# A change to a kernel

A Trainium2 kernel in raw Bass. Each change is traced through the code before it is run; then its result is given, and at the end why.

## The inputs

From the reference program:

~~~python
D_MODEL = 1024
BATCH = 1
SEQ = 256
DEPTH = 2
N_Q_HEADS = 8
N_KV_HEADS = 2
HEAD_DIM = 64
Q_GROUP = N_Q_HEADS // N_KV_HEADS
WINDOW = 128
BLOCK = 128
ROPE_THETA = 500000.0
ROT_DIM = HEAD_DIM // 4
ATTN_WIDTH = N_Q_HEADS * HEAD_DIM
KV_WIDTH = N_KV_HEADS * HEAD_DIM
NEG_INF = -1e30
CONV_WIDTH = D_MODEL // 2
CONV_K = 3
SSM_WIDTH = D_MODEL // 2
SSM_GROUP = 16
SSM_GROUPS = SSM_WIDTH // SSM_GROUP
SSM_STATE = 64
DT_MIN = 1e-3
DT_MAX = 1e-1
N_BRANCH = 3
GATE_WIDTH = N_BRANCH * D_MODEL
FFN_HIDDEN = -(-8 * D_MODEL // (3 * 256)) * 256
NORM_EPS = 1e-6
IN_SIZES = (ATTN_WIDTH, KV_WIDTH, KV_WIDTH, CONV_WIDTH, CONV_WIDTH, CONV_WIDTH, SSM_WIDTH, GATE_WIDTH)
IN_COLS = sum(IN_SIZES)
IN_SPLITS = tuple(int(v) for v in np.cumsum(IN_SIZES)[:-1])
EPS = 1e-6
CHUNK = 128
RET_HEADS = 4
RET_DK = 256
RET_DV = 512
RET_QK = RET_HEADS * RET_DK
RET_V = RET_HEADS * RET_DV
ROPE_BASE = 10000.0
SSD_INNER = 2 * D_MODEL
SSD_HEADDIM = 64
SSD_GROUPS = 4
SSD_STATE = 128
def setup_inputs(seed=0):
    out = dict(first_inputs(seed))
    for name, value in second_inputs(seed + 1).items():
        if name != "x":
            out[name + "_2"] = value
    return out
def setup_inputs(seed=0):
    import zlib
    import numpy as np
    out = dict(_drawn_inputs(seed))
    spreads = {}
    factors = {'b_gate': 5.222,
     'attn_sinks': 2.931,
     'ssm_a_re': 8.0,
     'ssm_b_re': 3.067,
     'ssm_b_im': 3.123,
     'ssm_c_re': 3.103,
     'ssm_c_im': 3.126,
     'conv_b_2': 2.879,
     'd_skip_2': 5.741,
     'ssd_norm_w_2': 3.835,
     'norm_ffn_w_2': 2.796,
     'final_norm_w_2': 2.89}
    for name, (base, spread) in spreads.items():
        noise = np.random.default_rng([zlib.crc32(name.encode()), seed]).standard_normal(out[name].shape)
        drawn = base * np.exp(spread * noise) if base else spread * noise
        out[name] = __import__('jax').numpy.asarray(drawn.astype(out[name].dtype))
    for name, factor in factors.items():
        out[name] = (out[name] * factor).astype(out[name].dtype)
    return out
~~~

## The kernel

This version passes the check below. Parts that the changes do not touch are left out, as marked.

~~~python
from contextlib import ExitStack
import concourse.bass as bass
from concourse import mybir
ALU = mybir.AluOpType
ACT = mybir.ActivationFunctionType
AX_X = mybir.AxisListType.X
F32 = mybir.dt.float32
F32R = mybir.dt.float32r
BF16 = mybir.dt.bfloat16
P = 128
T = 256
D = 1024
KD = D // P
DEPTH = 2
# ... lines 15 to 22 left out
HEADS, KV_HEADS, HD = 8, 2, 64
# ... lines 24 to 27 left out
STEP = 4
CH = T // STEP
PAIRS = 16
PC = 32
# ... lines 32 to 42 left out
SH, SP_, SG = 32, 64, 4
NI = 16
XB = 24
TRI = 3 * P
# ... lines 47 to 61 left out
P2_N = _at
# ... lines 63 to 165 left out
        49: (("pv", 4), ("pv", 5), ("pt", 6), ("pt_copy", 6), ("pt", 7), ("pt_copy", 7), ("pv_lo", 2),
            ("pv_copy", 2)),
        50: (("pv_lo", 3), ("pv", 6), ("pv", 7), ("pv_copy", 3)),
    },
)
# ... lines 171 to 207 stand in the diff
    40: (("pair_y", 15), ("ys", 15), ("z_sq", 12), ("z_mul", 15)),
    41: (("z_norm", 4), ("z_low", 3), ("z_cast", 4), ("z_norm", 5), ("z_low", 4), ("z_norm", 6), ("z_sq", 13),
        ("z_sq", 14)),
    42: (("z_sq", 15), ("z_cast", 5), ("z_low", 5), ("z_cast", 6), ("z_norm", 7), ("z_low", 6), ("z_norm", 8),
        ("z_cast", 7), ("z_low", 7), ("z_cast", 8), ("z_low", 8)),
    43: (("z_a", 3), ("z_m", 3), ("z_ms", 3), ("z_norm", 9), ("z_norm", 10)),
    44: (("z_ln", 3), ("z_nt", 3), ("z_cast", 9), ("z_low", 9), ("z_cast", 10), ("z_norm", 11), ("z_low", 10)),
    45: (("z_norm", 12), ("z_cast", 11), ("z_low", 11), ("z_cast", 12), ("z_low", 12), ("z_norm", 13),
        ("z_norm", 14)),
    46: (("z_cast", 13), ("z_low", 13), ("z_norm", 15)),
# ... lines 218 to 220 left out
    after = {0: ("mean",), 1: ("roots",), 2: ("tok",), 3: ("h", 0), 4: ("h", 1), 5: ("h", 2), 6: ("h", 3), 7: ("lows",),
             8: ("plain",), 9: ("moved",), 10: ("dt",), 11: ("dt_copy",), 12: ("dt_rows",), 13: ("softplus",)}
# ... lines 223 to 260 left out
P_N = max(P1_N, P2_N)
C1_FIRST = C1["rope_c"][0]
def hybrid_kernel(nc, weights, x_t, p_d, c1_d, c2_d, decay_d, out_t):
    with ExitStack() as ctx:
        top = [16512]
        def place(name, shape, dtype=F32, at=None, lead=0):
            n = 4
            for v in shape[1:]:
                n *= v
            n += 4 * lead
            if at is None:
                at = top[0]
                top[0] += -(-n // 32) * 32
            assert at + n <= nc.sbuf_usable_end, (name, at + n)
            if lead:
                flat = nc.alloc_sbuf_tensor_at(name, [shape[0], n // 4], dtype, offset=at)
                return flat[:, lead:].rearrange("p (a b) -> p a b", a=shape[1])
            return nc.alloc_sbuf_tensor_at(name, shape, dtype, offset=at)
        w_raw = place("w_raw", [P, RING, SLAB])
        gain2 = place("gain2", [P, KD])
        rtok = place("rtok", [P, 2])
        w_hi = place("w_hi", [P, RING, SLAB], F32R, lead=4)
        w_lo = place("w_lo", [P, RING, SLAB], F32R, lead=4)
        x_at = top[0]
        x_all = place("x_all", [P, 1, KD + KD * T], at=x_at - 32, lead=4)
        gain1, x = x_all[:, 0, 0:KD], x_all[:, 0, KD:].rearrange("p (k t) -> p k t", k=KD)
        h_hi = place("h_hi", [P, KD, T], F32R, x_at + 4 * KD * T, lead=4)
        top[0] += 4 * (2 * KD * T + 8)
        h_lo = place("h_lo", [P, KD, T], F32R, lead=4)
        work_at = top[0]
        work = place("work", [P, KD, T])
        norm_at = top[0]
        root = place("root", [P, T])
        rinv = place("rinv", [P, T])
# ... lines 295 to 301 stand in the diff
        p1 = place("p1", [P, P_N])
        fac = place("fac", [P, 2 * STEP, PAIRS])
        arena = top[0]
        def in_arena(name, at, shape, dtype=F32, lead=0):
            return place(name, shape, dtype, arena + at, lead)
# ... lines 307 to 315 left out
        u = in_arena("u", 24576, [P, N1, STEP, CH])
        qk = in_arena("qk", 28672, [P, 5, T])
        vrow = in_arena("vrow", 33792, [P, 2, P])
        prob = in_arena("prob", 34816, [P, HEADS, TRI])
# ... lines 320 to 325 left out
        probt = in_arena("probt", 88064, [P, 2, TRI])
# ... lines 327 to 344 left out
        ce = [in_arena("ce_re", 47104, [P, PAIRS, STEP, PC]), in_arena("ce_im", 75776, [P, PAIRS, STEP, PC])]
        u4 = place("u4", [P, N1, 4, CH + 1], at=work_at)
# ... lines 347 to 351 left out
        soft = place("soft", [P, 10, 2, HEADS], at=work_at + 4160)
        qt = in_arena("qt", 0, [P, 2 * RH, T])
        kt = in_arena("kt", 8192, [P, 2 * RH, T])
        vr = in_arena("vr", 16384, [P, 2, NI * P])
        r_hi = in_arena("r_hi", 0, [P, NI, T], F32R)
        r_lo = in_arena("r_lo", 16384, [P, NI, T], F32R)
# ... lines 358 to 360 left out
        rp = in_arena("rp", 32768, [P, 2, TRI])
        rdec = in_arena("rdec", 35840, [P, RH, TRI])
        lseg = in_arena("lseg", 38912, [P, 2, 2, TRI])
        xs = in_arena("xs", 45056, [P, NI, T])
        xdt = in_arena("xdt", 61440, [P, 2, NI * P])
        sq2 = in_arena("sq2", 61440, [P, 4, T])
        sqz = in_arena("sqz", 33792, [P, 4, T])
        s_hi = in_arena("s_hi", 61440, [P, NI, T], F32R)
        yr = in_arena("yr", 77824, [P, NI, T])
# ... lines 370 to 378 stand in the diff
        sg = in_arena("sg", 107520, [P, 2, T])
        pr = in_arena("pr", 109568, [P, 2, T])
        dts = place("dts", [P, 12, 2, SH], at=norm_at)
        bc = place("bc", [P, 2, SG, T], at=work_at)
        c2 = place("c2", [P, C2_N], at=c1_at + 4 * C1["rope_c"][0])
        p2 = p1
        cbm = place("cbm", [P, SG, TRI], at=p_at + 4 * P2_N)
        assert P2_N + SG * TRI <= P1_N and C2_N <= C1_N - C1["rope_c"][0]
        def par1(name, a=0, b=None):
            lo, hi = P1[name]
            return p1[:, lo + a:hi if b is None else lo + b]
        def par2(name, a=0, b=None):
            lo, hi = P2[name]
            return p2[:, lo + a:hi if b is None else lo + b]
        def con1(name):
            return c1[:, C1[name][0]:C1[name][1]]
# ... lines 395 to 397 left out
        mid = [ctx.enter_context(nc.psum_tensor(f"mid{i}", [P, 512], F32)) for i in range(4)]
        def sem(name):
            return ctx.enter_context(nc.semaphore(name))
# ... lines 401 to 403 left out
        used = sem("used")
# ... lines 405 to 424 left out
        rootb_ok = sem("rootb_ok")
        v_normb = sem("v_normb")
        pe_tok = sem("pe_tok")
        a_tok = sem("a_tok")
# ... lines 429 to 435 stand in the diff
        sq_ok = sem("sq_ok")
        mean_ok = sem("mean_ok")
        log_ok = sem("log_ok")
        root_ok = sem("root_ok")
# ... lines 440 to 504 left out
        v_qk = sem("v_qk")
        a_dt = sem("a_dt")
        v_dt = sem("v_dt")
        pe_dt = sem("pe_dt")
        pe_xt = sem("pe_xt")
# ... lines 510 to 516 stand in the diff
        pe_y2 = sem("pe_y2")
        v_ys = sem("v_ys")
        v_flo = sem("v_flo")
        v_gr = sem("v_gr")
        a_rhi = sem("a_rhi")
# ... lines 522 to 535 left out
        class Layer:
            def __init__(self, second, n):
                self.n = n
                self.slab = n * S2 + DEPTH * S1 if second else n * S1
                self.four = n * (T2 // 4) + DEPTH * (T1 // 4) if second else n * (T1 // 4)
# ... lines 541 to 620 left out
        def _(pe):
            mm = nc.tensor.matmul
            def mean(at, which):
                pe.wait_ge(sum_ok, at.norm + which + 1)
                mm(mid[0][:, 0:T], con1("ones_d"), work[:, 2, :], start=True, stop=True).then_inc(mean_ok, 1)
            def last_mean(part):
# ... lines 627 to 629 left out
                else:
                    pe.wait_ge(sq_ok, Final.norm * KD + KD)
                    mm(mid[0][:, 0:T], con1("ones_d"), work[:, KD - 1, :], start=False, stop=True).then_inc(mean_ok, 1)
# ... lines 633 to 636 left out
            def gained_mean():
                pe.wait_ge(sumb_ok, 1)
                mm(mid[1][:, 0:T], con1("ones_d"), sqm[:, 2, :], start=True, stop=True).then_inc(meanb_ok, 1)
# ... lines 640 to 786 left out
            def s5_lag(at):
# ... lines 788 to 790 left out
                for pair in range(PAIRS):
                    for i in range(1, STEP):
                        dst = mid[0][PC * i:PC * i + PC, pair * PC:(pair + 1) * PC]
                        mm(dst, bs[0][:, pair, i, :], cab[:, 0, pair, :], start=True, stop=False, tile_position=(0, PC * i))
                        last = mm(dst, bs[1][:, pair, i, :], cab[:, 1, pair, :], start=False, stop=True,
                                  tile_position=(0, PC * i))
                last.then_inc(pe_lag, 1)
            def s5_in(at, j):
# ... lines 799 to 804 left out
                for part in range(2):
                    for blk in range(N1):
                        cols = slice((part * N1 + blk) * CH, (part * N1 + blk + 1) * CH)
                        for c in range(4):
                            rows = slice(PC * c, PC * c + PC)
                            last = mm(mid[q][rows, cols], bt[:, part, 4 * blk + q, rows], u4[:, blk, q, 0:CH], start=True, stop=True,
                                      tile_position=(0, PC * c))
                last.then_inc(pe_bu, 1)
            def s5_out(at):
# ... lines 814 to 817 left out
                for blk in range(N1):
                    for j in range(STEP):
                        for q in range(4):
                            pair = blk * 4 + q
                            at_col = (blk % 2) * T + j * CH
                            dst = mid[2 + blk // 2][PC * q:PC * q + PC, at_col:at_col + CH]
                            if j:
                                mm(dst, lag[:, pair, j - 1, :], u4[:, blk, q, 1:CH + 1], start=True, stop=False,
                                   tile_position=(0, PC * q))
# ... lines 827 to 843 left out
                    last = nc.tensor.transpose(mid[1][:, r * P:(r + 1) * P], vt[:, r * P:(r + 1) * P], con1("ident"))
                last.then_inc(pe_v, 1)
            def scores(at, h):
# ... lines 847 to 851 left out
                rows = slice(HD * g, HD * g + HD)
                dst = mid[SCORE_BANKS[h % 3]]
                mm(dst[:, 0:P], qk[rows, a, 0:P], qk[rows, 4, 0:P], start=True, stop=True)
                mm(dst[:, P:TRI], qk[rows, a, P:T], qk[rows, 4, :], start=True, stop=True).then_inc(pe_s, 1)
# ... lines 856 to 863 left out
                    last = nc.tensor.transpose(mid[1 + h % 2][:, j * P:(j + 1) * P], prob[:, h, j * P:(j + 1) * P], con1("ident"))
                last.then_inc(pe_t, 1)
            def values(at, h):
# ... lines 867 to 872 left out
                rows = slice(HD * g, HD * g + HD)
                mm(mid[0][rows, 0:T], vrow[:, 0, rows], probt[:, h % 2, 0:T], start=True, stop=False,
                   tile_position=(0, HD * g))
                mm(mid[0][rows, P:T], vrow[:, 1, rows], probt[:, h % 2, T:TRI], start=False, stop=True,
                   tile_position=(0, HD * g)).then_inc(pe_pv, 1)
# ... lines 878 to 962 left out
            def ret_mean(at, h):
# ... lines 964 to 966 left out
                mm(mid[3][:, 0:T], con1("ones_i"), sq2[:, 0, :], start=True, stop=True).then_inc(pe_rm, 1)
            def dt(at):
                pe.wait_ge(v_dt, at.n * 4 + 1)
# ... lines 970 to 972 left out
                for j in range(2):
                    for c in range(4):
                        rows = slice(SH * c, SH * c + SH)
                        last = mm(mid[1][rows, 0:T], w[:, 2 * c + j, :], work[:, 2 * c + j, :], start=j == 0, stop=j == 1,
                                  tile_position=(0, SH * c))
                last.then_inc(pe_dt, 1)
            def dt_rows(at):
                pe.wait_ge(a_dt, at.n * 4 + 1)
                for r in range(2):
                    last = mm(mid[0][:, r * SH:(r + 1) * SH], dth[:, r * P:(r + 1) * P], pick[:, :], start=True, stop=True)
                last.then_inc(pe_dt, 1)
            def dt_sums(at):
                pe.wait_ge(consts2, 16)
                pe.wait_ge(v_dt, at.n * 4 + 3)
                pe.wait_ge(a_yr, at.n * 16 + 16)
                tri = con2("tri")
                la = dts[:, 8, :, :]
                a0 = 2 * SH
# ... lines 991 to 1002 stand in the diff
                    pe.wait_ge(v_xdt, at.n * 8 + (m - 1))
                elif m == 1:
                    pe.wait_ge(v_rp, at.n * 4 + 4)
                for b in range(2):
                    for r in range(2):
                        c = (2 * b + r) * P
                        last = nc.tensor.transpose(mid[1 + m % 2][:, c:c + P], xs[:, 2 * m + b, r * P:(r + 1) * P],
                                                   con1("ident"))
                last.then_inc(pe_xt, 1)
            def c_times_b(at, g):
                if g == 0:
                    pe.wait_ge(consts2, 16)
                    pe.wait_ge(a_xs, at.n * XB + XB)
                    pe.wait_ge(v_dt, at.n * 4 + 4)
                else:
# ... lines 1018 to 1035 stand in the diff
                    pe.wait_ge(v_ys, at.n * 16 + (b - 1))
                if b % 2 and means_ahead(b):
                    pe.wait_ge(v_zm, at.n * 4 + means_ahead(b))
                dst = mid[2 + b % 2]
                for n in range(2):
                    h = 2 * b + n
                    rows = slice(SP_ * n, SP_ * n + SP_)
                    mm(dst[rows, 0:T], xdt[:, 0, h * SP_:(h + 1) * SP_], mt[:, n, 0:T], start=True, stop=False,
                       tile_position=(0, SP_ * n))
                    last = mm(dst[rows, P:T], xdt[:, 1, h * SP_:(h + 1) * SP_], mt[:, n, T:TRI],
                              start=False, stop=True, tile_position=(0, SP_ * n))
                last.then_inc(pe_y2, 1)
            def ssd_mean(at, g):
                pe.wait_ge(p_zsum, at.n * 4 + (g + 1))
                pe.wait_ge(v_ys, at.n * 16 + values_ahead(g))
                mm(mid[3][:, 0:T], con1("ones_i"), zq[:, :], start=True, stop=True).then_inc(pe_zm, 1)
            def second_slab(at, i):
# ... lines 1053 to 1056 left out
                elif i < SO_S:
# ... lines 1058 to 1060 left out
                    elif part == 1:
                        slabs_long(at, i, RO_T + 2 * n + 1, 2, NI, r_hi, r_lo,
                                   (lambda k: pe.wait_ge(v_flo, at.n * NI + (k + 1))) if n == 0 else None)
                elif i < SO_S + KD:
                    slab_k8(at, i, SO_T + i - SO_S)
                elif i < WO_S:
                    n, part = (i - SO_S - KD) // 2, (i - SO_S) % 2
                    if part == 0:
                        slabs_long(at, i, SO_T + KD + n, 2, NI, s_hi, s_lo,
                                   (lambda k: pe.wait_ge(v_slo, at.n * NI + (Z_ORDER.index(k) + 1))) if n == 0 else None)
# ... lines 1071 to 1078 left out
            for n in range(DEPTH):
                at = Layer(True, n)
                for task in tasks2():
# ... lines 1082 to 1097 left out
                    elif task[0] == "dt_rows":
                        dt_rows(at)
                    elif task[0] == "dt_sums":
                        dt_sums(at)
                    elif task[0] == "xdt":
# ... lines 1103 to 1110 stand in the diff
                        ssd_mean(at, task[1])
                ffn(at, True)
            last_mean(1)
        def wait_x(eng, at, second, which, b):
            if which == 1:
# ... lines 1116 to 1118 left out
        def next_gain(at):
            return gain2 if at.split + 1 == DEPTH else (p1[:, 0:KD] if at.split + 1 < 2 * DEPTH else None)
        @block.scalar
        def _(act):
            def split(at, i):
# ... lines 1124 to 1126 left out
                nc.scalar.copy(w_hi[:, slot, :], w_raw[:, slot, :]).then_inc(hi_done, 1)
# ... lines 1128 to 1133 left out
            def gained(at, second, b):
                gain = (par2 if second else par1)("g_ffn", b, b + 1)
                wait_x(act, at, second, 1, b)
                nc.scalar.activation(g_hi[:, b, :], x[:, b, :], ACT.Identity, scale=gain).then_inc(gain_hi, 1)
            def ln_exp():
                nc.scalar.preload_act_table_set("natural_log_exp_and_others")
            def roots_of(at, which):
                act.wait_ge(mean_ok, at.norm + (which + 1))
                nc.scalar.activation(root[:, :], mid[0][:, 0:T], ACT.Ln, bias=EPS).then_inc(log_ok, 1)
                act.wait_ge(log_ok, at.norm + (which + 1))
                nc.scalar.activation(rinv[:, :], root[:, :], ACT.Exp, scale=-0.5).then_inc(root_ok, 1)
            def middle_roots(at):
# ... lines 1146 to 1148 left out
                nc.scalar.activation(rinv[:, :], root[:, :], ACT.Exp, scale=-0.5).then_inc(root_ok, 1)
            def plain_roots():
                act.wait_ge(meanb_ok, 1)
                nc.scalar.activation(root[:, :], mid[0][:, 0:T], ACT.Ln, bias=EPS).then_inc(logb_ok, 1)
                act.wait_ge(logb_ok, 1)
                nc.scalar.activation(r1[:, :], root[:, :], ACT.Exp, scale=-0.5).then_inc(rootb_ok, 1)
            def cast_h(at, j):
                act.wait_ge(hf_ok, at.split * 4 + (j + 1))
                nc.scalar.copy(h_hi[:, 2 * j:2 * j + 2, :], work[:, 2 * j:2 * j + 2, :]).then_inc(hhi_ok, 1)
            def raw(gain, b):
                nc.scalar.activation(g_hi[:, b, :], x[:, b, :], ACT.Identity, scale=gain[:, b:b + 1]).then_inc(start_hi, 1)
            def residual(at, second, b):
# ... lines 1161 to 1165 left out
                if at.split + 1 == 2 * DEPTH:
                    nc.scalar.activation(xg[:, b, :], x[:, b, :], ACT.Identity, scale=con1("g_final")[:, b:b + 1]).then_inc(xg_ok, 1)
                if at.split + 1 == DEPTH:
                    nc.scalar.activation(sqm[:, b, :], x[:, b, :], ACT.Square, scale=con1("g_mid")[:, b:b + 1]).then_inc(sqm_ok, 1)
            def ffn(at, second):
# ... lines 1171 to 1178 left out
                def pair(now, first):
# ... lines 1180 to 1213 left out
            def prep_c(at):
# ... lines 1215 to 1218 left out
                nc.scalar.activation(tiny[:, 27, :], tiny[:, 6, :], ACT.Sin, bias=HALF_PI).then_inc(a_prep, 1)
# ... lines 1220 to 1232 left out
            def turned_copy(at, g):
                part, first = g // 4, 4 * (g % 4)
                act.wait_ge(pe_tr, at.n * 8 + (g + 1))
                nc.scalar.copy(bt[:, part, first:first + 4, :].rearrange("p a s -> p (a s)"), mid[g % 4][:, :]).then_inc(a_bt, 1)
            def lag_copy(at, j):
                act.wait_ge(v_lag, at.n + 1)
                for i in range(j + 1):
                    row = STEP - 1 - (j - i)
# ... lines 1241 to 1251 left out
            def gelu(at):
                nc.scalar.preload_act_table(ACT.Gelu_apprx_tanh)
                for blk in range(N1):
# ... lines 1255 to 1258 left out
                    nc.scalar.copy(ys_hi[:, blk, :], ysg[:, blk, :]).then_inc(a_yshi, 1)
                nc.scalar.preload_act_table(ACT.Sigmoid)
            def probs(at, h):
# ... lines 1262 to 1264 left out
                nc.scalar.copy(probt[:, h % 2, :], mid[1 + h % 2][:, 0:TRI]).then_inc(a_pt, 1)
            def attended(at, a):
                act.wait_ge(pe_pv, at.n * 8 + (2 * a + 2))
                nc.scalar.copy(o_hi[:, a, :], mid[0][:, 0:T]).then_inc(a_ohi, 1)
            def glu_high(at, n):
                act.wait_ge(v_yv, at.n * 2 + (n + 1))
                nc.scalar.copy(yv_hi[:, 2 * n:2 * n + 2, :], yv[:, 2 * n:2 * n + 2, :]).then_inc(a_yvhi, 1)
            def mixed_high(at, n):
                act.wait_ge(v_mg, at.n * 4 + (n + 1))
                nc.scalar.copy(h_hi[:, 2 * n:2 * n + 2, :], work[:, 2 * n:2 * n + 2, :]).then_inc(a_mhi, 1)
            def first_slab(at, i):
# ... lines 1276 to 1287 left out
                elif i < G0:
# ... lines 1289 to 1293 left out
                    if part == 2:
                        wait_out(act, at, i)
                        nc.scalar.copy(cv_hi[:, b, :], cy[:, b % 2, :]).then_inc(a_chi, 1)
# ... lines 1297 to 1317 left out
            for b in range(KD // 2):
                nc.scalar.activation(xd[:, b, :], x[:, b, :], ACT.Identity, scale=gain1[:, b:b + 1]).then_inc(a_xd, 1)
            prep_c(start)
            ln_exp()
            def cast_x(j):
# ... lines 1323 to 1326 left out
                nc.scalar.copy(g_hi[:, 2 * j:2 * j + 2, :], xd[:, 2 * j:2 * j + 2, :]).then_inc(start_hi, 2)
# ... lines 1328 to 1340 left out
            for n in range(DEPTH):
                at = Layer(False, n)
                for task in tasks1(n):
# ... lines 1344 to 1357 left out
                    elif task[0] == "vt_copy":
                        act.wait_ge(pe_v, n + 1)
                        nc.scalar.copy(vrow[:, :, :], mid[1][:, 0:T]).then_inc(a_v, 1)
# ... lines 1361 to 1369 left out
            def values(at, c):
# ... lines 1371 to 1373 left out
                for r in range(2):
                    b = 2 * (c % 2) + r
                    nc.scalar.activation(vr[:, r, c * VCOLS:(c + 1) * VCOLS], acc[b][:, :], ACT.Identity,
                                         scale=rtok[:, r:r + 1]).then_inc(out[b], 2)
# ... lines 1378 to 1381 left out
            def ret_out(at, h):
                act.wait_ge(pe_ry, at.n * 4 + (h + 1))
                for e in range(2):
                    nc.scalar.copy(yr[:, 4 * h + 2 * e:4 * h + 2 * e + 2, :], mid[e][:, :]).then_inc(a_yr, 1)
                    nc.scalar.activation(sq2[:, 2 * e:2 * e + 2, :], mid[e][:, :], ACT.Square).then_inc(a_yr, 1)
            def z_roots(at, g):
# ... lines 1388 to 1390 left out
                nc.scalar.activation(rr[:, g, :], rr[:, g, :], ACT.Exp, scale=-0.5).then_inc(a_zroot, 1)
            def roots(at, lo, hi):
                which = 0 if lo == 0 else 1
                ln_exp()
                act.wait_ge(v_rm, at.n * 4 + hi)
                nc.scalar.activation(rr[:, lo:hi, :], ms[:, lo:hi, :], ACT.Ln).then_inc(a_log2, 1)
                act.wait_ge(a_log2, at.n * 2 + (which + 1))
                nc.scalar.activation(rr[:, lo:hi, :], rr[:, lo:hi, :], ACT.Exp, scale=-0.5).then_inc(a_root2, 1)
            def dt_copy(at):
                act.wait_ge(pe_dt, at.n * 3 + 1)
                nc.scalar.copy(dth[:, :], mid[1][:, 0:T]).then_inc(a_dt, 1)
            def dt(at):
                act.wait_ge(v_dt, at.n * 4 + 2)
                nc.scalar.activation(dts[:, 2, :, :], dts[:, 1, :, :], ACT.Exp, scale=-1.0).then_inc(a_dt, 1)
                nc.scalar.activation(dts[:, 7, 0, :], par2("a_log"), ACT.Exp).then_inc(a_dt, 1)
# ... lines 1406 to 1427 stand in the diff
            def cast_s(at, j):
                act.wait_ge(v_pr, at.n * 16 + (j + 1))
                nc.scalar.copy(s_hi[:, Z_ORDER[j], :], pr[:, j % 2, :]).then_inc(a_shi, 1)
            def second_slab(at, i):
# ... lines 1432 to 1435 left out
                elif X20 <= i < GR20:
# ... lines 1437 to 1441 left out
                    nc.scalar.activation(cv[:, b % 2, :], acc[i % 4][:, 0:T], ACT.Identity, scale=evac_conv,
                                         bias=par2("conv_b", b, b + 1)).then_inc(a_cv, 1)
# ... lines 1444 to 1469 left out
            for n in range(DEPTH):
                at = Layer(True, n)
                act.dma_start(rdec[:, :, :], decay_d).then_inc(decays, 16)
                for task in tasks2():
# ... lines 1474 to 1485 left out
                    elif task[0] == "tok":
                        act.wait_ge(pe_tok, n + 1)
                        nc.scalar.copy(rtok[:, :], mid[2][:, 0:2]).then_inc(a_tok, 1)
# ... lines 1489 to 1493 left out
                        roots(at, task[1], task[2])
                    elif task[0] == "dt_copy":
                        dt_copy(at)
                    elif task[0] == "dt_act":
# ... lines 1498 to 1503 stand in the diff
                        ln_exp()
                        z_roots(at, task[1])
                    elif task[0] == "z_cast":
                        cast_s(at, task[1])
# ... lines 1508 to 1510 left out
        def _(dve):
            tt, ts, stt = nc.vector.tensor_tensor, nc.vector.tensor_scalar, nc.vector.scalar_tensor_tensor
            copy = nc.vector.tensor_copy
            ADD, SUB, MUL, MAX, MIN = ALU.add, ALU.subtract, ALU.mult, ALU.max, ALU.min
# ... lines 1515 to 1521 left out
            def split(at, i):
                slot = i % RING
                dve.wait_ge(hi_done, at.slab + (i + 1))
                tt(w_lo[:, slot, :], w_raw[:, slot, :], w_hi[:, slot, :].bitcast(F32), SUB).then_inc(lo_v, 1)
            def gained(at, second, b):
# ... lines 1527 to 1529 left out
                stt(g_lo[:, b, :], x[:, b, :], gain, g_hi[:, b, :].bitcast(F32), MUL, SUB).then_inc(gain_lo, 1)
# ... lines 1531 to 1543 left out
            def scaled_first(j):
                a = slice(2 * j, 2 * j + 2)
                tt(work[:, a, :], xd[:, a, :], rinv[:, :].unsqueeze(1).to_broadcast([P, 2, T]), MUL).then_inc(hf_ok, 1)
            def low_h(at, j):
                dve.wait_ge(hhi_ok, at.split * 4 + (j + 1))
                a = slice(2 * j, 2 * j + 2)
                tt(h_lo[:, a, :], work[:, a, :], h_hi[:, a, :].bitcast(F32), SUB).then_inc(h_ok, 1)
            def raw(split_n, gain, b):
                dve.wait_ge(start_hi, split_n * KD + (b + 1))
                stt(g_lo[:, b, :], x[:, b, :], gain[:, b:b + 1], g_hi[:, b, :].bitcast(F32), MUL, SUB).then_inc(start_lo, 1)
# ... lines 1554 to 1609 left out
            def ffn(at, second, own=None):
# ... lines 1611 to 1616 left out
                def pair(now, first):
                    for b in range(2):
# ... lines 1619 to 1634 left out
                        copy(f_hi[:, k, :], f_prod[:, b:b + 1, :]).then_inc(ff_hi, 1)
                        dve.wait_ge(ff_hi, now.ffn + (b + 1))
                        tt(f_lo[:, k, :], f_prod[:, b:b + 1, :], f_hi[:, k, :].bitcast(F32), SUB).then_inc(ff_lo, 1)
# ... lines 1638 to 1642 left out
                if at.split + 1 == DEPTH:
                    tt(gain2[:, :], p1[:, 0:KD], con1("g_mid"), MUL).then_inc(v_gain2, 1)
# ... lines 1645 to 1774 left out
            def power(at, own, p):
# ... lines 1776 to 1780 left out
                lo, hi = P1["b_re"][0], P1["b_im"][1]
# ... lines 1782 to 1891 left out
            def glu_low(at, n):
                mine = slice(2 * n, 2 * n + 2)
                dve.wait_ge(a_yvhi, at.n * 2 + (n + 1))
                tt(yv_lo[:, mine, :], yv[:, mine, :], yv_hi[:, mine, :].bitcast(F32), SUB).then_inc(v_yvlo, 1)
            def mixed_low(at, n):
                mine = slice(2 * n, 2 * n + 2)
                dve.wait_ge(a_mhi, at.n * 4 + (n + 1))
                tt(h_lo[:, mine, :], work[:, mine, :], h_hi[:, mine, :].bitcast(F32), SUB).then_inc(v_mlo, 1)
            def first_slab(at, own, i):
# ... lines 1901 to 1903 left out
                if U0 <= i < raw_end(at.n):
                    wait_used(dve, at, i)
                    tt(u[:, i - U0, :, :].rearrange("p j k -> p k j"), bank[:, 0:T].rearrange("p (k j) -> p k j", j=STEP),
                       rinv[:, :].rearrange("p (k j) -> p k j", j=STEP), MUL).then_inc(out[i % 4], 1)
# ... lines 1908 to 1980 left out
            for j in range(4):
# ... lines 1982 to 1986 left out
                tt(g_lo[:, 2 * j:2 * j + 2, :], xd[:, 2 * j:2 * j + 2, :], g_hi[:, 2 * j:2 * j + 2, :].bitcast(F32),
                   SUB).then_inc(start_lo, 2)
# ... lines 1989 to 1994 left out
            for n in range(DEPTH):
                at = Layer(False, n)
                for task in tasks1(n):
# ... lines 1998 to 2041 left out
                    elif task[0] == "normalize":
                        normalize(at, own)
                    elif task[0] == "gelu_lo":
                        gelu(at)
                    elif task[0] == "pv_lo":
# ... lines 2047 to 2055 stand in the diff
                wait_used(dve, at, i)
                first, second = acc[(i - 1) % 4][:, 0:T], acc[i % 4][:, 0:T]
                t0, t1 = rp[:, 0, 0:T], rp[:, 1, 0:T]
                tt(dst[:, 2 * h, :], first, con2("cos"), MUL)
                tt(t0, second, con2("sin"), MUL)
# ... lines 2061 to 2063 left out
                tt(dst[:, 2 * h, :], dst[:, 2 * h, :], t0, SUB)
# ... lines 2065 to 2077 left out
            def dt(at, own):
                dve.wait_ge(pe_dt, at.n * 3 + 2)
                tt(dts[:, 0, :, :], mid[0][:, 0:2 * SH].rearrange("p (r h) -> p r h", r=2),
                   par2("dt_b").unsqueeze(1).to_broadcast([P, 2, SH]), ADD).then_inc(dve_step2, 1)
                dve.wait_ge(dve_step2, own.next())
                stt(dts[:, 1, :, :], dts[:, 0, :, :], -1.0, dts[:, 0, :, :], MUL, MAX).then_inc(v_dt, 1)
                dve.wait_ge(a_dt, at.n * 4 + 3)
                e, s, s2, q = (dts[:, k, :, :] for k in (2, 3, 4, 5))
# ... lines 2086 to 2101 left out
                dve.wait_ge(dve_step2, own.next())
                stt(dts[:, 6, :, :], dts[:, 0, :, :], 0.0, q, MAX, ADD).then_inc(dve_step2, 1)
                dve.wait_ge(dve_step2, own.next())
                stt(dts[:, 8, :, :], dts[:, 6, :, :], -1.0, dts[:, 7, 0, :].unsqueeze(1).to_broadcast([P, 2, SH]),
                    MUL, MUL).then_inc(v_dt, 1)
# ... lines 2107 to 2116 stand in the diff
                    dve.wait_ge(decays, at.n * 16 + 16)
                elif h >= 2:
                    dve.wait_ge(pe_ry, at.n * 4 + (h - 1))
                tt(rp[:, h % 2, :], mid[2][:, 0:TRI], rdec[:, h, :], MUL).then_inc(v_rp, 1)
            def newton(own, m, root_):
# ... lines 2122 to 2134 left out
            def roots(at, own, lo, hi):
                dve.wait_ge(a_root2, at.n * 2 + (1 if lo == 0 else 2))
                newton(own, ms[:, lo:hi, :], rr[:, lo:hi, :])
            def turned_xs(at, m):
# ... lines 2139 to 2144 left out
                last.then_inc(v_xdt, 1)
            def c_times_b(at, g):
                dve.wait_ge(pe_cb, at.n * 4 + (g + 1))
                tt(cbm[:, g, :], mid[0][:, 0:TRI], con2("tri"), MUL).then_inc(v_cb, 1)
            def pair(at, b):
# ... lines 2150 to 2152 left out
                else:
                    dve.wait_ge(v_cb, at.n * 4 + 4)
                both = cbm[:, b // 4, :].unsqueeze(1).to_broadcast([P, 2, TRI])
                tt(mt[:, :, :], lseg[:, b % 2, :, :], both, MUL).then_inc(v_m, 1)
            def pair_y(at, b):
# ... lines 2158 to 2160 left out
            def z_mul(at, b):
# ... lines 2162 to 2164 left out
            def z_norm(at, j):
                blk = Z_ORDER[j]
                if j >= 2:
                    dve.wait_ge(v_slo, at.n * NI + (j - 1))
                stt(pr[:, j % 2, :], xs[:, blk, :], par2("norm", blk, blk + 1), rr[:, blk // 4, :], MUL, MUL).then_inc(v_pr, 1)
            def z_low(at, j):
                blk = Z_ORDER[j]
                dve.wait_ge(a_shi, at.n * 16 + (j + 1))
                tt(s_lo[:, blk, :], pr[:, j % 2, :], s_hi[:, blk, :].bitcast(F32), SUB).then_inc(v_slo, 1)
# ... lines 2174 to 2176 left out
            def low_r(at, b):
                dve.wait_ge(a_rhi, at.n * 16 + (b + 1))
                tt(r_lo[:, b, :], pr[:, b % 2, :], r_hi[:, b, :].bitcast(F32), SUB).then_inc(v_flo, 1)
            def second_slab(at, own, i):
# ... lines 2181 to 2187 left out
                elif GR20 <= i < Z20:
# ... lines 2189 to 2191 left out
                    if b >= 2:
                        dve.wait_ge(v_flo, at.n * NI + (b - 1))
                    tt(y, sg[:, b % 2, :], yr[:, b, :], MUL).then_inc(dve_step2, 1)
                    dve.wait_ge(dve_step2, own.next())
                    tt(y, y, rr[:, b // 4, :], MUL).then_inc(v_gr, 1)
# ... lines 2197 to 2207 left out
                elif SO_S + KD <= i < WO_S:
                    n, part = (i - SO_S - KD) // 2, (i - SO_S) % 2
                    if part == 1:
# ... lines 2211 to 2219 left out
                        copy(m_hi[:, n, :], work[:, n, :]).then_inc(dve_step2, 1)
                        dve.wait_ge(dve_step2, own.next())
                        tt(m_lo[:, n, :], work[:, n, :], m_hi[:, n, :].bitcast(F32), SUB).then_inc(v_mlo2, 1)
# ... lines 2223 to 2231 left out
            for n in range(DEPTH):
                at = Layer(True, n)
                for task in tasks2():
# ... lines 2235 to 2250 left out
                    elif task[0] == "lows":
                        for j in range(4):
                            low_h(at, j)
                        nc.vector.tensor_reduce(pick[:, :], con1("ident").rearrange("p (c h) -> p h c", h=SH), AX_X,
                                                ADD).then_inc(v_dt, 1)
# ... lines 2256 to 2295 left out
            for j in range(3):
                pair = slice(2 * j, 2 * j + 2)
                tt(work[:, pair, :], xg[:, pair, :], rinv[:, :].unsqueeze(1).to_broadcast([P, 2, T]), MUL).then_inc(hf_ok, 1)
def kernel(x, norm_mix, w_in, b_gate, attn_sinks, w_attn_o, conv_w, w_conv_o, ssm_a_re, ssm_a_im, ssm_b_re, ssm_b_im,
# ... lines 2300 to 2332 left out
    at = 0
# ... lines 2334 to 2341 left out
    for n in range(DEPTH):
# ... lines 2343 to 2359 left out
        def put(name, value):
            lo, hi = P1[name]
# ... lines 2362 to 2383 left out
    for n in range(DEPTH):
# ... lines 2385 to 2401 left out
        def put2(name, value):
            lo, hi = P2[name]
# ... lines 2404 to 2414 left out
    def put_c1(name, value):
        lo, hi = C1[name]
# ... lines 2417 to 2442 left out
    tri = np.concatenate([i <= j, np.ones((P, P), bool), i <= j], axis=1)
# ... lines 2444 to 2462 left out
~~~

## The check

Each version is built for the chip and then run in the instruction-level simulator with its race detector on. The run must end, and the outputs must be finite and agree with the reference within bounds. A version can fail by a data race, a semaphore race, a deadlock, NaN or inf, wrong values, a read of memory that it has not written, or a refusal by the build. The simulator fills memory that was never written with NaN and refuses most reads of bytes that still belong to an earlier tile.

## Change 1, to the kernel above

~~~diff
--- before.py
+++ after.py
@@ -171,37 +171,38 @@
 def tasks1(n):
     return [t for i in range(FI0) for t in (("slab", i),) + ORDER1[n].get(i, ())]
 ORDER2 = {
+    1: (("rows",),),
     3: (("cb", 0),),
     6: (("cb", 1),),
     9: (("cb", 2),),
     12: (("cb", 3),),
-    13: (("sums", 0), ("seg", 0), ("sums", 1), ("seg", 1)),
+    13: (("seg", 0), ("seg", 1)),
     16: (("pair", 0),),
-    17: (("pair_y", 0), ("pair", 1), ("sums", 2)),
+    17: (("pair_y", 0), ("pair", 1), ),
     18: (("ys", 0),),
-    19: (("sums", 3), ("pair_y", 1)),
-    20: (("ys", 1), ("seg", 2), ("seg", 3), ("pair", 2), ("pair_y", 2), ("pair", 3), ("sums", 4)),
-    21: (("z_mul", 0), ("sums", 5), ("seg", 4)),
+    19: (("pair_y", 1),),
+    20: (("ys", 1), ("seg", 2), ("seg", 3), ("pair", 2), ("pair_y", 2), ("pair", 3), ),
+    21: (("z_mul", 0), ("seg", 4)),
     22: (("z_sq", 0), ("pair_y", 3), ("z_mul", 1), ("seg", 5), ("ys", 2), ("pair", 4)),
-    23: (("z_sq", 1), ("ys", 3), ("sums", 6)),
-    24: (("seg", 6), ("z_mul", 2), ("sums", 7), ("pair_y", 4), ("pair", 5), ("z_mul", 3)),
+    23: (("z_sq", 1), ("ys", 3), ),
+    24: (("seg", 6), ("z_mul", 2), ("pair_y", 4), ("pair", 5), ("z_mul", 3)),
     25: (("ys", 4), ("z_mul", 4), ("seg", 7), ("z_sq", 2), ("z_sq", 3), ("z_a", 0), ("z_sq", 4), ("pair_y", 5),
         ("pair", 6), ("ys", 5), ("z_mul", 5)),
     26: (("pair_y", 6), ("ys", 6), ("pair", 7), ("z_mul", 6)),
-    27: (("sums", 8), ("z_sq", 5), ("z_m", 0), ("z_ms", 0), ("seg", 8)),
-    28: (("sums", 9), ("z_sq", 6), ("pair_y", 7), ("ys", 7), ("z_mul", 7), ("z_ln", 0), ("z_nt", 0), ("z_norm", 0),
+    27: (("z_sq", 5), ("z_m", 0), ("z_ms", 0), ("seg", 8)),
+    28: (("z_sq", 6), ("pair_y", 7), ("ys", 7), ("z_mul", 7), ("z_ln", 0), ("z_nt", 0), ("z_norm", 0),
         ("pair", 8)),
-    29: (("seg", 9), ("sums", 10), ("sums", 11)),
+    29: (("seg", 9), ),
     30: (("pair_y", 8), ("pair", 9), ("z_sq", 7), ("z_cast", 0), ("seg", 10), ("z_norm", 1)),
     31: (("pair_y", 9), ("pair", 10), ("z_low", 0)),
     32: (("seg", 11), ("ys", 8), ("z_norm", 2), ("ys", 9), ("z_cast", 1), ("z_low", 1), ("z_a", 1), ("z_cast", 2)),
-    33: (("z_m", 1), ("z_ms", 1), ("sums", 12), ("pair_y", 10), ("pair", 11), ("seg", 12), ("z_mul", 8),
+    33: (("z_m", 1), ("z_ms", 1), ("pair_y", 10), ("pair", 11), ("seg", 12), ("z_mul", 8),
         ("z_mul", 9)),
     34: (("pair_y", 11), ("ys", 10), ("pair", 12), ("z_sq", 8), ("z_norm", 3), ("z_ln", 1), ("z_low", 2),
-        ("sums", 13), ("seg", 13), ("z_sq", 9)),
+        ("seg", 13), ("z_sq", 9)),
     35: (("ys", 11), ("pair_y", 12), ("z_cast", 3), ("z_mul", 10), ("z_mul", 11), ("ys", 12), ("pair", 13)),
-    36: (("z_nt", 1), ("sums", 14), ("seg", 14)),
-    37: (("pair_y", 13), ("ys", 13), ("pair", 14), ("z_sq", 10), ("z_sq", 11), ("sums", 15), ("seg", 15),
+    36: (("z_nt", 1), ("seg", 14)),
+    37: (("pair_y", 13), ("ys", 13), ("pair", 14), ("z_sq", 10), ("z_sq", 11), ("seg", 15),
         ("z_mul", 12), ("z_mul", 13)),
     38: (("z_a", 2), ("z_m", 2), ("z_ms", 2), ("pair_y", 14), ("pair", 15)),
     39: (("ys", 14), ("z_ln", 2), ("z_nt", 2), ("z_mul", 14)),
@@ -295,7 +296,7 @@
         rtmp = place("rtmp", [P, T])
         zpad_at = top[0]
         zpad = place("zpad", [P, 8 + T])
-        sel = place("sel", [P, SH], F32R)
+        pick = place("pick", [P, SH])
         c1_at = top[0]
         c1 = place("c1", [P, C1_N])
         p_at = top[0]
@@ -370,9 +371,14 @@
         s_lo = in_arena("s_lo", 77824, [P, NI, T], F32R)
         zq = in_arena("zq", 32768, [P, T])
         mt = in_arena("mt", 94208, [P, 2, TRI])
-        pick = in_arena("pick", 94208, [P, SH])
         cv = in_arena("cv", 97280, [P, 2, T])
-        sums = in_arena("sums", 97280, [P, T], F32R)
+        sums = in_arena("sums", 97280, [P, T])
+        even = in_arena("even", 97280, [P, 2, T])
+        odd0 = place("odd0", [P, T], at=zpad_at)
+        odd1 = place("odd1", [P, T], at=p_at + 4 * (P2_N + SG * TRI))
+        assert P2_N + SG * TRI + T <= P_N + 2 * STEP * PAIRS
+        upto = ((even[:, 0, :], even[:, 1, :]), (odd0[:, :], odd1[:, :]))
+        rows_d = nc.dram_tensor("rows_d", (DEPTH, NI, 2 * T), F32).ap()
         dth = in_arena("dth", 99328, [P, T])
         ms = in_arena("ms", 99328, [P, 4, T])
         rr = in_arena("rr", 103424, [P, 4, T])
@@ -429,7 +435,6 @@
         consts2 = sem("consts2")
         decays = sem("decays")
         params = sem("params")
-        v_sel = sem("v_sel")
         pad_ok = sem("pad_ok")
         xg_ok = sem("xg_ok")
         stored = sem("stored")
@@ -510,7 +515,8 @@
         v_xdt = sem("v_xdt")
         pe_cb = sem("pe_cb")
         v_cb = sem("v_cb")
-        pe_bc = sem("pe_bc")
+        rows_out = sem("rows_out")
+        rows_in = [sem(f"rows_in{j}") for j in range(2)]
         a_seg = sem("a_seg")
         a_l = sem("a_l")
         v_m = sem("v_m")
@@ -991,12 +997,8 @@
                 mm(mid[0][:, a0:a0 + SH], tri[:, 0:P], la[:, 0, :], start=True, stop=True)
                 mm(mid[0][:, a0 + SH:a0 + 2 * SH], tri[:, P:T], la[:, 0, :], start=True, stop=False)
                 mm(mid[0][:, a0 + SH:a0 + 2 * SH], tri[:, T:TRI], la[:, 1, :], start=False, stop=True)
-                for k in range(2):
-                    rows = slice(SH * k, SH * k + SH)
-                    mm(mid[0][rows, P:P + T], la[:, 0, :], tri[:, 0:T], start=True, stop=False, tile_position=(0, SH * k))
-                    last = mm(mid[0][rows, T:P + T], la[:, 1, :], tri[:, T:TRI], start=False, stop=True,
-                              tile_position=(0, SH * k))
-                last.then_inc(pe_dt, 1)
+                mm(mid[0][0:SH, P:P + T], la[:, 0, :], tri[:, 0:T], start=True, stop=False)
+                mm(mid[0][0:SH, T:P + T], la[:, 1, :], tri[:, T:TRI], start=False, stop=True).then_inc(pe_dt, 1)
             def turn_xs(at, m):
                 pe.wait_ge(a_xs, at.n * XB + (2 * m + 2))
                 if m >= 2:
@@ -1018,18 +1020,6 @@
                     pe.wait_ge(v_cb, at.n * 4 + g)
                 mm(mid[0][:, 0:T], bc[:, 0, g, 0:P], bc[:, 1, g, :], start=True, stop=True)
                 mm(mid[0][:, T:TRI], bc[:, 0, g, P:T], bc[:, 1, g, P:T], start=True, stop=True).then_inc(pe_cb, 1)
-            def sums_of_pair(at, b):
-                if b >= 2:
-                    pe.wait_ge(a_seg, at.n * 16 + (b - 1))
-                elif b == 0:
-                    pe.wait_ge(v_sel, 1)
-                    pe.wait_ge(v_cb, at.n * 4 + 4)
-                    pe.wait_ge(v_xdt, at.n * 8 + 8)
-                    pe.wait_ge(v_dt, at.n * 4 + 4)
-                for n in range(2):
-                    pick = sel[:, 2 * b + n:2 * b + n + 1].to_broadcast([P, P])
-                    last = mm(mid[b % 2][:, n * T:(n + 1) * T], pick, sums[:, :], start=True, stop=True)
-                last.then_inc(pe_bc, 1)
             def ssd_values(at, b):
                 pe.wait_ge(v_m, at.n * 16 + (b + 1))
                 if b >= 2:
@@ -1103,8 +1093,6 @@
                         turn_xs(at, task[1])
                     elif task[0] == "cb":
                         c_times_b(at, task[1])
-                    elif task[0] == "sums":
-                        sums_of_pair(at, task[1])
                     elif task[0] == "pair_y":
                         ssd_values(at, task[1])
                     elif task[0] == "z_m":
@@ -1406,22 +1394,37 @@
             def dt_sums(at):
                 act.wait_ge(pe_dt, at.n * 3 + 3)
                 act.wait_ge(a_xs, at.n * XB + XB)
-                nc.scalar.copy(sums[0:2 * SH, :], mid[0][0:2 * SH, P:P + T]).then_inc(a_dt, 1)
+                nc.scalar.copy(sums[0:SH, :], mid[0][0:SH, P:P + T]).then_inc(a_dt, 1)
+                act.wait_ge(a_dt, at.n * 4 + 4)
+                act.dma_start(rows_d[at.n, :, :].rearrange("b (n t) -> (b n) t", n=2), sums[0:SH, :]).then_inc(rows_out, 16)
+            def row_load(at, b):
+                if b % 2 == 0:
+                    act.dma_start(even[:, :, :].rearrange("p n t -> p (n t)"),
+                                  rows_d[at.n, b, :].partition_broadcast(P)).then_inc(rows_in[0], 16)
+                else:
+                    for n in range(2):
+                        act.dma_start(upto[1][n], rows_d[at.n, b, n * T:(n + 1) * T].partition_broadcast(P)).then_inc(rows_in[1], 16)
+            def rows(at):
+                act.wait_ge(rows_out, at.n * 16 + 16)
+                for b in range(2):
+                    row_load(at, b)
             def pair(at, b):
-                act.wait_ge(pe_bc, at.n * 16 + (b + 1))
+                act.wait_ge(rows_in[b % 2], (at.n * 8 + b // 2 + 1) * (32 if b % 2 else 16))
                 if b >= 2:
                     act.wait_ge(v_m, at.n * 16 + (b - 1))
                 elif b == 0:
                     act.wait_ge(v_dt, at.n * 4 + 4)
                 for n in range(2):
                     h = 2 * b + n
-                    upto = mid[b % 2][:, n * T:(n + 1) * T]
-                    nc.scalar.activation(lseg[:, b % 2, n, 0:T], upto, ACT.Relu, scale=-1.0, bias=dts[:, 9, 0, h:h + 1])
-                    last = nc.scalar.activation(lseg[:, b % 2, n, T:TRI], upto[:, P:T], ACT.Relu, scale=-1.0,
+                    row = upto[b % 2][n]
+                    nc.scalar.activation(lseg[:, b % 2, n, 0:T], row, ACT.Relu, scale=-1.0, bias=dts[:, 9, 0, h:h + 1])
+                    last = nc.scalar.activation(lseg[:, b % 2, n, T:TRI], row[:, P:T], ACT.Relu, scale=-1.0,
                                                 bias=dts[:, 9, 1, h:h + 1])
                 last.then_inc(a_seg, 1)
                 act.wait_ge(a_seg, at.n * 16 + (b + 1))
                 nc.scalar.activation(lseg[:, b % 2, :, :], lseg[:, b % 2, :, :], ACT.Exp, scale=-1.0).then_inc(a_l, 1)
+                if b + 2 < NI:
+                    row_load(at, b + 2)
             def cast_r(at, b):
                 act.wait_ge(v_gr, at.n * 16 + (b + 1))
                 nc.scalar.copy(r_hi[:, b, :], pr[:, b % 2, :]).then_inc(a_rhi, 1)
@@ -1498,6 +1501,8 @@
                         dt(at)
                     elif task[0] == "dt_sums":
                         dt_sums(at)
+                    elif task[0] == "rows":
+                        rows(at)
                     elif task[0] == "seg":
                         pair(at, task[1])
                     elif task[0] == "z_ln":
@@ -2047,9 +2052,6 @@
                         attended(at, task[1])
                 ffn(at, False, own)
             dve.wait_ge(consts2, 16)
-            nc.vector.memset(sel[2 * SH:P, :].bitcast(F32), 0.0)
-            tt(sel[0:2 * SH, :], con1("ident")[0:2 * SH, 0:SH], con1("ident")[0:2 * SH, SH:2 * SH],
-               ADD).then_inc(v_sel, 1)
             def turned(at, own, i):
                 dst = qt if i < K20 else kt
                 h = (i - (Q20 if i < K20 else K20)) // 2
@@ -2107,10 +2109,7 @@
             def dt_sums(at):
                 dve.wait_ge(pe_dt, at.n * 3 + 3)
                 dve.wait_ge(a_dt, at.n * 4 + 4)
-                nc.vector.memset(sums[2 * SH:P, :].bitcast(F32), 0.0)
-                copy(dts[:, 9, :, :], mid[0][:, 2 * SH:4 * SH].rearrange("p (r h) -> p r h", r=2))
-                lo = sums[SH:2 * SH, :]
-                tt(lo, mid[0][SH:2 * SH, P:P + T], lo.bitcast(F32), SUB).then_inc(v_dt, 1)
+                copy(dts[:, 9, :, :], mid[0][:, 2 * SH:4 * SH].rearrange("p (r h) -> p r h", r=2)).then_inc(v_dt, 1)
             def ret_scores(at, h):
                 dve.wait_ge(pe_rs, at.n * 4 + (h + 1))
                 if h == 0:
~~~

### Trace

1. Hunks in order.
- `ORDER2`: adds `("rows",)` at key 1 and drops every `("sums", b)`.
- `sel` (F32R) becomes `pick` (F32), both [P, 32]. The arena `pick` at 94208 goes.
- `sums` becomes F32. New: `even` (arena 97280), `odd0` (`zpad_at`), `odd1` (behind `cbm`), `upto`, and DRAM `rows_d`.
- Semaphores: `v_sel` and `pe_bc` go; `rows_out` and `rows_in[0..1]` come.
- PE `dt_sums`: one 32-row product instead of two. `sums_of_pair` and its dispatch go.
- ACT: `dt_sums` stores to DRAM; `row_load` and `rows` are new; `pair` reads SBUF rows.
- DVE: the `sel` setup goes, and `dt_sums` keeps only the `dts[:, 9]` copy.

2. `pick`. It takes 32*4 = 128 bytes, as `sel` did, so later addresses stay. The writer is the DVE reduce in "lows", ending in `.then_inc(v_dt, 1)`. The reader is PE `dt_rows`, which waits `a_dt` n*4+1. That increment is from `dt_copy`, after `pe_dt` n*3+1, after PE `dt` waited `v_dt` n*4+1. The write is ordered before the read. `mt` at 94208 no longer shares its bytes.

3. PE `dt_sums`. The product writes `mid[0][0:32, 128:384]` with K=128, M=32, N=256. The second adds into columns 256:384 with N=128, matching `tri[:, T:TRI]`. Does a `start=True` break an open group? The groups at columns 64:96 and 96:128 are complete before it, and the two new products run consecutively in quadrant 0. The second finds bits set on 256:384 by the first. The values are the prefix sums for 32 heads. `pe_dt` still receives one increment, reaching n*3+3.

4. ACT copy and PSUM. ACT copies `mid[0][0:SH, P:P+T]` after `pe_dt` 3 and increments `a_dt`. Its earlier increments are one in `dt_copy` and two in `dt`, so this one gives n*4+4. DVE reads the same bank only after `a_dt` n*4+4, so no bank conflict arises. DVE gives `v_dt` n*4+4 on its copy. PE `c_times_b(0)` waits on that before rewriting `mid[0]`. The removed DVE low-part write needed no other wait.

5. DRAM round trip. `rows_d[n]` is 16 x 512, viewed as 32 x 256, and row 2b+n is head h. `sums[0:32]` has the same shape. The store follows `act.wait_ge(a_dt, at.n * 4 + 4)`, so the copy has landed. `rows` waits `rows_out` n*16+16, a full increment of the sole store. The Trainium skill's DMA page says queue order alone is no order between dependent DMAs; this wait supplies it. Layers use different parts of `rows_d`.

6. Bytes of `even`. It covers 97280 to 99328: `sums` in the first 1024, and exactly the two slots of `cv`. `dth` and `ms` begin at 99328, and `mt` ends at 94208+3072 = 97280. Could the load overwrite `sums` before it is stored? `rows_out` closes that. Could it hit a live `cv` slot 1? ACT `dt_sums` waits `a_xs` n*24+24, the full count of convolution blocks. In layer 1, ACT itself writes `cv` after its own last Relu of `even`, proved complete by `a_seg`.

7. Row-load counts. Even b: one DMA, +16. b=0 waits (0+0+1)*16 = 16; b=2 waits 32; b=14 waits 128. Layer 1, b=0 waits 9*16 = 144. Odd b: two DMAs, +32. b=1 waits 32, b=3 waits 64, b=15 waits 256, and layer 1 b=1 waits 288. Loads per layer are b=0,1 in `rows` and b=2..15 from pairs 0..13, eight of each parity. The next load of a parity is issued only after the previous count was waited, so an early engine completion of another load cannot fill it. The two odd DMAs share a semaphore, but the wait needs all 32.

8. Reuse of a row slot. Can `row_load(b + 2)` overwrite rows still being read? The readers are the four Relus; `last.then_inc(a_seg, 1)` is followed by `act.wait_ge(a_seg, at.n * 16 + (b + 1))` ahead of the load. ACT is strict FIFO, so the fourth covers the first three. The Exp between reads only `lseg`. For b=6, the load of b=8 goes to `even` after `a_seg` 7; for b=13, b=15 goes to the odd rows after 14.

9. `odd0` takes 1024 of `zpad`'s 1056 bytes, including the leading eight columns. Is `zpad` needed in the second kind of layer, with its pad columns intact for n=1? Both first-kind layers run before the second-kind loop. The printed second convolution evacuates to `cv` from `acc`; its taps are left out. No printed line reads `zpad` there. This stays a residual exposure, not a finding.

10. `odd1` starts at float P2_N+1536, where `cbm` ends, and takes 256 floats. The new assert bounds it by the end of `fac`, 2*4*16 = 128 floats past `p1`. `fac` belongs by its shape to the S5 layers, finished earlier. `place` rounds to 32 bytes, which only adds room. The parameter load line is left out; `cbm` beside it is live over nearly the same span.

11. Waits lost with `sums_of_pair(0)`, besides that on the removed `v_sel`: `v_cb` 4, `v_xdt` 8, `v_dt` 4. PE `ssd_values(0)` writes `mid[2]`, which odd `turn_xs` transposes used, and reads `xdt`. Does anything still order it? It waits `v_m` n*16+1, from DVE `pair(0)`. DVE is FIFO, and if its `turned_xs` tasks precede key 16, that increment follows `v_xdt` 8. Those tasks' positions are left out, though the removed PE wait at key 13 had needed them all. `cbm` is waited by DVE itself with `dve.wait_ge(v_cb, at.n * 4 + 4)`.

12. ACT lost the `pe_bc` wait before writing `lseg` at 38912. `rdec` spans 35840 to 41984 and overlaps it. Its last DVE read leads to `v_rp` 4, then the values and `pe_ry` 4, then ACT `ret_out`, whose `a_yr` 16 PE requires before giving `pe_dt` 3. ACT waited on that in `dt_sums`, so the overwrite is ordered. `sqz` ends at 37888, below `lseg`.

13. Arithmetic and operands. `row` is [P, 256] with every partition holding head h's sums; `row[:, P:T]` is 128 wide and fits `T:TRI`. Relu takes SBUF F32 with a [P, 1] bias, legal on ACT. The old high plus low rows gave the same number. The DMAs are plain F32 copies without cast, and the source may be a broadcast. `b == 0` still waits `v_dt` n*4+4 for `dts[:, 9]`.

14. Task order. "rows" must follow "dt_sums" on ACT, else `rows_out` is never met. The position of "dt_sums" is left out, but PE's `cb` 0 at key 3 already waits `v_dt` n*4+4, so it lies before that point. Whether it lies before key 1 is not printed.

15. Weighing: every printed chain closes, and no fault is certain. Remaining exposures are the hidden place of "dt_sums" and hidden use of `zpad` in second-kind layers. The riskiest new access is the reload into `even` while ACT computes; `act.wait_ge(a_seg, at.n * 16 + (b + 1))` closes it. The forecast is a pass.

Verdict before the run: it passes the check (chance of passing: 80 in 100).

### Result

The version passed the check. It also gave the right result on a Trainium2 chip.

## Why change 1 passed

A near version failed with a data race:

~~~text
RaceCondition: Single-core race (core 0)
WRITE(sg_141) without proper synchronization with prior op WRITE(upto1_137) that updates rows_in1 to 32, but this WRITE only waited on rows_in1 >= 16. The prior op is SDMA packets on HWDGE queue of Activation (qActDynamicHW) engines 0,1,2,3,4,5,6,7,8,9,10,11,12,13,14,15 (#10 on engine 0).
Prior Instruction I-18038 : ACT DMACopy out=[dt.float32@upto1_137_set:[[512, 128], [1, 512]]] in=[dt.float32@rows_d_set+1536:[[0, 128], [1, 512]]] queue=qActDynamicHW mode=Copy oob_is_err=True cce_op=AluOpType.bypass single_packet=False ant_dge_precooked=True  update:S[rows_in1]+=16
[cut]
~~~

From that version to this one (the hunks that bear on the fault; 2 others are left out):

~~~diff
--- before.py
+++ after.py
@@ -374,5 +374,9 @@
         cv = in_arena("cv", 97280, [P, 2, T])
         sums = in_arena("sums", 97280, [P, T])
-        upto = [in_arena("upto0", 97280, [P, 2, T]), in_arena("upto1", 107520, [P, 2, T])]
+        even = in_arena("even", 97280, [P, 2, T])
+        odd0 = place("odd0", [P, T], at=zpad_at)
+        odd1 = place("odd1", [P, T], at=p_at + 4 * (P2_N + SG * TRI))
+        assert P2_N + SG * TRI + T <= P_N + 2 * STEP * PAIRS
+        upto = ((even[:, 0, :], even[:, 1, :]), (odd0[:, :], odd1[:, :]))
         rows_d = nc.dram_tensor("rows_d", (DEPTH, NI, 2 * T), F32).ap()
         dth = in_arena("dth", 99328, [P, T])
@@ -1395,13 +1399,16 @@
                 act.dma_start(rows_d[at.n, :, :].rearrange("b (n t) -> (b n) t", n=2), sums[0:SH, :]).then_inc(rows_out, 16)
             def row_load(at, b):
-                act.dma_start(upto[b % 2][:, :, :].rearrange("p n t -> p (n t)"),
-                              rows_d[at.n, b, :].partition_broadcast(P)).then_inc(rows_in[b % 2], 16)
+                if b % 2 == 0:
+                    act.dma_start(even[:, :, :].rearrange("p n t -> p (n t)"),
+                                  rows_d[at.n, b, :].partition_broadcast(P)).then_inc(rows_in[0], 16)
+                else:
+                    for n in range(2):
+                        act.dma_start(upto[1][n], rows_d[at.n, b, n * T:(n + 1) * T].partition_broadcast(P)).then_inc(rows_in[1], 16)
             def rows(at):
                 act.wait_ge(rows_out, at.n * 16 + 16)
-                act.wait_ge(v_gr, at.n * 16 + 16)
                 for b in range(2):
                     row_load(at, b)
             def pair(at, b):
-                act.wait_ge(rows_in[b % 2], at.n * 128 + (b // 2 + 1) * 16)
+                act.wait_ge(rows_in[b % 2], (at.n * 8 + b // 2 + 1) * (32 if b % 2 else 16))
                 if b >= 2:
                     act.wait_ge(v_m, at.n * 16 + (b - 1))
~~~

It could most easily have broken over where the odd rows live. They are reloaded by DMA through most of the pair work of each second-kind layer, so their bytes must be free that whole time. `odd0 = place("odd0", [P, T], at=zpad_at)` and the `odd1` line behind `cbm` keep them apart from `sg`.

The near version put `upto1` at 107520 with 2048 bytes, exactly the range of `sg = in_arena("sg", 107520, [P, 2, T])`. The message's source offset 1536 is 3*512: the load of b=3 in layer 0, which brings `rows_in1` to 32. ACT issues it at the end of `pair(at, 1)`, after waiting only for 16. The later `sg` write had therefore seen 16, with the next load still in flight. That near version's `v_gr` wait stands before the first load, so it orders earlier work ahead of the loads; it cannot order a later write of `sg` behind a reload still in flight. The writer of `sg` is left out.

The new version drops that wait because `sg` is no longer shared. Two separate pieces need two DMAs per odd b, so the wait steps by 32: b=1 waits 32, b=3 waits 64, b=15 waits 256. Reuse of a row slot is held by `act.wait_ge(a_seg, at.n * 16 + (b + 1))`.

The addresses come from the code and the race from the message. The skill's DMA page supplies the rule that only the full increment means landed data.

The trace in hindsight. The forecast was right. Steps 7 and 8 close the counts and the slot reuse; steps 9 and 10 examine the new home of the odd rows, where the near version broke, but never compare it with `sg` or `pr`. Step 15 ranks the reload into `even` as riskiest, though the near fault lay in the odd rows.



Steps 9, 11 and 14 rest partly on left-out lines: uses of `zpad`, the place of the DVE `turned_xs` tasks and the place of "dt_sums". Step 10 infers the end of `fac`'s use from its shape. The simulator pass settles these for the simulated run: no race on `zpad` or `fac`, and no deadlock from "rows" at key 1. The chip run gave the right result, which does not by itself exclude a rare race.

To carry over. When DMA-reloaded buffers are placed over existing SBUF bytes, compare their byte range with every tensor read or written between the first load and the last read of the reloaded rows, since a wait before the first load orders only earlier uses, not writes that fall between the reloads. When one load is split into two DMAs on one semaphore, recount every wait on it.
